# Opening group of the trunk kernel put under one manual schedule, with a reordered three-term matmul loop and moved constant loads

A Trainium2 kernel in Tile, reviewed for correctness before it was run.

## The reference

~~~python
import math
import jax, jax.numpy as jnp
from jax import lax
import numpy as np
D_MODEL = 2048
BATCH = 1
SEQ = 256
DEPTH = 2
N_MIXERS = 2
N_HEADS = 8
HEAD_DIM_QK = 128
HEAD_DIM_V = 256
Q_BLOCK = 128
D_RNN = D_MODEL
N_RNN_BLOCKS = 8
RNN_BLOCK = D_RNN // N_RNN_BLOCKS
CONV_WIDTH = 4
RG_C = 8.0
D_FF = 4 * D_MODEL
D_PLE = 256
N_ATTN = (DEPTH + 1) // 2
N_REC = DEPTH // 2
EPS = 1e-6
kernel_name = 'hybrid_diffattn_rglru_sqrelu_ple'
def rmsnorm(x, g):
    xf = x.astype(jnp.float32)
    y = xf * lax.rsqrt(jnp.mean(xf * xf, axis=-1, keepdims=True) + EPS)
    return (y * g.astype(jnp.float32)).astype(x.dtype)
def lambda_init(layer_idx):
    return 0.8 - 0.6 * math.exp(-0.3 * layer_idx)
def diff_attention(xn, w_qkv, g_q, g_k, lam_q1, lam_k1, lam_q2, lam_k2, g_sub, w_o, lam0):
    B, S, _ = xn.shape
    nq = N_HEADS * 2 * HEAD_DIM_QK
    qkv = xn @ w_qkv
    q, k, v = jnp.split(qkv, [nq, 2 * nq], axis=-1)
    q = rmsnorm(q.reshape(B, S, N_HEADS, 2, HEAD_DIM_QK), g_q)
    k = rmsnorm(k.reshape(B, S, N_HEADS, 2, HEAD_DIM_QK), g_k)
    v = v.reshape(B, S, N_HEADS, HEAD_DIM_V)
    lam = (jnp.exp(jnp.sum(lam_q1.astype(jnp.float32) * lam_k1.astype(jnp.float32)))
           - jnp.exp(jnp.sum(lam_q2.astype(jnp.float32) * lam_k2.astype(jnp.float32)))
           + lam0)
    slopes = jnp.exp2(-8.0 * jnp.arange(1, N_HEADS + 1, dtype=jnp.float32) / N_HEADS)
    scale = HEAD_DIM_QK ** -0.5
    n_blk = S // Q_BLOCK
    qb = q.reshape(B, n_blk, Q_BLOCK, N_HEADS, 2, HEAD_DIM_QK).transpose(1, 0, 2, 3, 4, 5)
    k_pos = jnp.arange(S)
    def block(args):
        q_blk, start = args
        s = jnp.einsum('bqhcd,bkhcd->bhcqk', q_blk, k,
                       preferred_element_type=jnp.float32) * scale
        q_pos = start + jnp.arange(Q_BLOCK)
        dist = (q_pos[:, None] - k_pos[None, :]).astype(jnp.float32)
        s = s - slopes[None, :, None, None, None] * dist
        s = jnp.where(dist >= 0, s, -jnp.inf)
        pr = jax.nn.softmax(s, axis=-1)
        attn = pr[:, :, 0] - lam * pr[:, :, 1]
        return jnp.einsum('bhqk,bkhd->bqhd', attn, v,
                          preferred_element_type=jnp.float32)
    o = lax.map(block, (qb, jnp.arange(n_blk) * Q_BLOCK))
    o = o.transpose(1, 0, 2, 3, 4).reshape(B, S, N_HEADS, HEAD_DIM_V)
    o = rmsnorm(o, g_sub) * (1.0 - lam0)
    return o.reshape(B, S, N_HEADS * HEAD_DIM_V).astype(xn.dtype) @ w_o
def rglru_block(xn, w_in, conv_w, conv_b, w_ga, b_ga, w_gx, b_gx, lam, w_o):
    B, S, _ = xn.shape
    u = xn @ w_in
    gate, xr = jnp.split(u, 2, axis=-1)
    y = jax.nn.gelu(gate, approximate=True)
    xc = lax.conv_general_dilated(
        xr, conv_w[:, None, :].astype(xr.dtype), window_strides=(1,),
        padding=[(CONV_WIDTH - 1, 0)], dimension_numbers=('NWC', 'WIO', 'NWC'),
        feature_group_count=D_RNN) + conv_b
    xb = xc.reshape(B, S, N_RNN_BLOCKS, RNN_BLOCK)
    r = jax.nn.sigmoid((jnp.einsum('bsni,nij->bsnj', xb, w_ga).reshape(B, S, D_RNN)
                        + b_ga).astype(jnp.float32))
    ig = jax.nn.sigmoid((jnp.einsum('bsni,nij->bsnj', xb, w_gx).reshape(B, S, D_RNN)
                         + b_gx).astype(jnp.float32))
    log_a = -RG_C * r * jax.nn.softplus(-lam.astype(jnp.float32))
    a = jnp.exp(log_a)
    b = jnp.sqrt(-jnp.expm1(2.0 * log_a)) * (ig * xc.astype(jnp.float32))
    def combine(left, right):
        a1, b1 = left
        a2, b2 = right
        return a1 * a2, a2 * b1 + b2
    _, h = lax.associative_scan(combine, (a, b), axis=1)
    return (h.astype(xn.dtype) * y) @ w_o
def sqrelu_mlp(xn, w_up, w_down):
    return jnp.square(jax.nn.relu(xn @ w_up)) @ w_down
def setup_inputs(seed: int = 0) -> dict:
    key = jax.random.key(seed)
    ks = jax.random.split(key, 32)
    f32 = jnp.float32
    D, H, DK, DV = D_MODEL, N_HEADS, HEAD_DIM_QK, HEAD_DIM_V
    def nrm(k, shape, scale):
        return jax.random.normal(k, shape, f32) * scale
    def gain(k, shape):
        return 1.0 + 0.05 * jax.random.normal(k, shape, f32)
    a_c = jax.random.uniform(ks[20], (N_REC, D_RNN), f32, 0.9, 0.999)
    s = a_c ** (1.0 / RG_C)
    lam_rec = jnp.log(s) - jnp.log1p(-s)
    return {
        'x': jax.random.normal(ks[0], (BATCH, SEQ, D), f32),
        'p': jax.random.normal(ks[1], (DEPTH, BATCH, SEQ, D_PLE), f32),
        'g_mix': gain(ks[2], (DEPTH, D)),
        'g_mlp': gain(ks[3], (DEPTH, D)),
        'g_ple': gain(ks[4], (DEPTH, D)),
        'w_qkv': nrm(ks[5], (N_ATTN, D, 4 * H * DK + H * DV), D ** -0.5),
        'g_q': gain(ks[6], (N_ATTN, DK)),
        'g_k': gain(ks[7], (N_ATTN, DK)),
        'lam_q1': nrm(ks[8], (N_ATTN, DK), 0.1),
        'lam_k1': nrm(ks[9], (N_ATTN, DK), 0.1),
        'lam_q2': nrm(ks[10], (N_ATTN, DK), 0.1),
        'lam_k2': nrm(ks[11], (N_ATTN, DK), 0.1),
        'g_sub': gain(ks[12], (N_ATTN, DV)),
        'w_o_attn': nrm(ks[13], (N_ATTN, H * DV, D), (H * DV) ** -0.5),
        'w_in_rec': nrm(ks[14], (N_REC, D, 2 * D_RNN), D ** -0.5),
        'conv_w': nrm(ks[15], (N_REC, CONV_WIDTH, D_RNN), CONV_WIDTH ** -0.5),
        'conv_b': nrm(ks[16], (N_REC, D_RNN), 0.01),
        'w_gate_a': nrm(ks[17], (N_REC, N_RNN_BLOCKS, RNN_BLOCK, RNN_BLOCK), RNN_BLOCK ** -0.5),
        'b_gate_a': nrm(ks[18], (N_REC, D_RNN), 0.01),
        'w_gate_x': nrm(ks[19], (N_REC, N_RNN_BLOCKS, RNN_BLOCK, RNN_BLOCK), RNN_BLOCK ** -0.5),
        'b_gate_x': nrm(ks[21], (N_REC, D_RNN), 0.01),
        'lam_rec': lam_rec,
        'w_o_rec': nrm(ks[22], (N_REC, D_RNN, D), D_RNN ** -0.5),
        'w_up': nrm(ks[23], (DEPTH, D, D_FF), D ** -0.5),
        'w_down': nrm(ks[24], (DEPTH, D_FF, D), D_FF ** -0.5),
        'w_ple_proj': nrm(ks[25], (DEPTH, D_PLE, D), D_PLE ** -0.5),
        'w_ple_gate': nrm(ks[26], (DEPTH, D, D), D ** -0.5),
    }
def reference(x, p, g_mix, g_mlp, g_ple, w_qkv, g_q, g_k, lam_q1, lam_k1, lam_q2,
              lam_k2, g_sub, w_o_attn, w_in_rec, conv_w, conv_b, w_gate_a, b_gate_a,
              w_gate_x, b_gate_x, lam_rec, w_o_rec, w_up, w_down, w_ple_proj,
              w_ple_gate):
    h = x
    for i in range(DEPTH):
        xn = rmsnorm(h, g_mix[i])
        j = i // N_MIXERS
        if i % N_MIXERS == 0:
            mix = diff_attention(xn, w_qkv[j], g_q[j], g_k[j], lam_q1[j], lam_k1[j],
                                 lam_q2[j], lam_k2[j], g_sub[j], w_o_attn[j],
                                 lambda_init(i))
        else:
            mix = rglru_block(xn, w_in_rec[j], conv_w[j], conv_b[j], w_gate_a[j],
                              b_gate_a[j], w_gate_x[j], b_gate_x[j], lam_rec[j],
                              w_o_rec[j])
        h = h + mix
        h = h + sqrelu_mlp(rmsnorm(h, g_mlp[i]), w_up[i], w_down[i])
        ple_gate = jax.nn.sigmoid(rmsnorm(h, g_ple[i]) @ w_ple_gate[i])
        h = h + ple_gate * (p[i] @ w_ple_proj[i])
    return h
_drawn_inputs = setup_inputs
def setup_inputs(seed=0):
    import zlib
    import numpy as np
    out = dict(_drawn_inputs(seed))
    spreads = {}
    factors = {'g_ple': 7.817, 'conv_b': 4.552, 'b_gate_a': 64.0, 'b_gate_x': 30.094}
    for name, (base, spread) in spreads.items():
        noise = np.random.default_rng([zlib.crc32(name.encode()), seed]).standard_normal(out[name].shape)
        drawn = base * np.exp(spread * noise) if base else spread * noise
        out[name] = __import__('jax').numpy.asarray(drawn.astype(out[name].dtype))
    for name, factor in factors.items():
        out[name] = (out[name] * factor).astype(out[name].dtype)
    return out
~~~

## The kernel before

This version passed the check below.

Parts that the change does not touch are left out, as marked.

~~~python
import math
from contextlib import ExitStack
import concourse.bass as bass
import concourse.tile as tile
from concourse import mybir
from concourse.masks import make_identity
from concourse._compat import with_exitstack
F32 = mybir.dt.float32
F32R = mybir.dt.float32r
AF = mybir.ActivationFunctionType
ALU = mybir.AluOpType
AX = mybir.AxisListType
ENG = mybir.EngineType
PSUM = bass.MemoryType.PSUM
P = 128
D = 2048
SEQ = 256
NT = SEQ // P
NH = 8
DK = 128
DV = 256
DFF = 4 * D
DPLE = 256
NB = 512
EPS = 1e-6
KT_D = D // P
KC = 4
SK = 2
W_RAW = 3
W_SPLIT = 4
GW_AT = 2
GELU_C = math.sqrt(2.0 / math.pi)
NEG = -3.0e38
def lambda_init(i):
    return 0.8 - 0.6 * math.exp(-0.3 * i)
class Chunk:
    ring = 0
    def __init__(self, src, nk):
        self.nk, self.raw, self.pre = nk, None, None
        self.pieces = [(lambda raw: raw[:, :nk], src)]
class Sub:
    own, blocks, form = None, None, None
    def __init__(self, chunk, k0):
        self.chunk, self.k0, self.hi, self.lo = chunk, k0, None, None
class Group:
    def __init__(self, w, k0, nk, n0, lhs, evict, flip=False):
        self.lhs, self.evict, self.nk, self.flip, self.subs, self.pre = lhs, evict, nk, flip, [], {}
        for c in range(0, nk, KC):
            n = min(KC, nk - c)
            r0 = (k0 + c) * P
            src = w[r0 : r0 + n * P, n0 : n0 + NB].rearrange("(c p) n -> p c n", p=P)
            ch = Chunk(src, n)
            self.subs += [Sub(ch, s) for s in range(0, n, SK)]
S3, S1, S2, S4, X11, X12, X22, X21 = range(8)
FORMS = (
# ... lines 56 to 58 left out
SUMS = {"U1": ("W11", "W12"), "T2": ("U1", "W22"), "T4": ("T2", "W21"), "T3": ("W12", "W22")}
BT = 4
class Batch:
    def __init__(self, seven, hi, lo):
        self.seven, self.hi, self.lo = seven, hi, lo
    def lhs(self, kt, t):
        return self.form(kt // 2, ((X11, X12), (X21, X22))[t][kt % 2])
    def form(self, j, f):
        f -= 0 if self.seven else X11
        return self.hi[:, j, f], self.lo[:, j, f]
class Blocks:
    def __init__(self, w, b, n0):
        r0 = b * BT * P
        rows = w[r0 : r0 + BT * P].rearrange("(c p) n -> p c n", p=P)
        self.chunks = [Chunk(rows[:, :, n0 + i * NB : n0 + (i + 1) * NB], BT) for i in range(2)]
        for c in self.chunks:
            c.ring = 1
        self.sums = {}
    def of(self, name):
        if name in self.sums:
            return self.sums[name]
        return self.chunks[int(name[2]) - 1].raw[:, int(name[1]) - 1 :: 2]
class SevenGroup:
    flip = False
    def __init__(self, w, batches, n0, hid, middle, evict):
        self.hid, self.middle, self.evict, self.subs, self.pre = hid, middle, evict, [], {}
        self.what = []
        for b, seven in batches:
            bl = Blocks(w, b, n0)
            if seven:
                for i, (form, _, _) in enumerate(FORMS):
                    s = Sub(bl.chunks[0 if form in ("W11", "W21") else 1], 0)
                    s.blocks, s.form = bl, i
                    self.subs.append(s)
                    self.what.append((b, i, None))
            else:
                for n in range(2):
                    for j in range(BT // SK):
                        self.subs.append(Sub(bl.chunks[n], j * SK))
                        self.what.append((b, None, (n, j)))
        self.first, self.last = {}, {}
        for i, (_, form, nj) in enumerate(self.what):
            for k in [FORMS[form][2]] if nj is None else self.plain(nj[0]):
                self.first.setdefault(k, i)
                self.last[k] = i
        self.mid = max(self.last[k] for k in ("P1", "P5", "P6", "P7"))
    @staticmethod
    def plain(n):
        return (("P2", "P4"), ("P3", "Z"))[n]
    def products(self, i, s):
        b, form, nj = self.what[i]
        x, out = self.hid[b], []
        if nj is None:
            _, f, k = FORMS[form]
            for j in range(2):
                out.append((k,) + x.form(j, f) + (s.hi[:, j], s.lo[:, j]))
        else:
            n, j = nj
            for t in range(NT):
                for kk in range(SK):
                    out.append((self.plain(n)[t],) + x.lhs(2 * j + kk, t) + (s.hi[:, kk], s.lo[:, kk]))
        res = []
        for n, o in enumerate(out):
            k = o[0]
            same = [m for m, q in enumerate(out) if q[0] == k]
            res.append(o + (self.first[k] == i and n == same[0], self.last[k] == i and n == same[-1]))
        return res
@with_exitstack
def trunk_kernel(ctx: ExitStack, tc, a, out):
    nc = tc.nc
    cp = ctx.enter_context(tc.tile_pool(name="cp", bufs=1))
    wraw = ctx.enter_context(tc.tile_pool(name="wraw", bufs=W_RAW))
    wsp = ctx.enter_context(tc.tile_pool(name="wsp", bufs=W_SPLIT))
    xp = ctx.enter_context(tc.tile_pool(name="xp", bufs=2))
    wk = ctx.enter_context(tc.tile_pool(name="wk", bufs=2))
    def t4(shape, dtype=F32):
        return wk.tile(shape, dtype, tag="t4", name="t4", bufs=3)
    def v4(shape, dtype=F32):
        return wk.tile(shape, dtype, tag="v4", name="v4", bufs=2)
    def t2(shape, dtype=F32):
        return wk.tile(shape, dtype, tag="t2", name="t2", bufs=3)
    def t1(shape, dtype=F32):
        return wk.tile(shape, dtype, tag="t1", name="t1", bufs=3)
    def big(shape, dtype=F32):
        return wk.tile(shape, dtype, tag="big", name="big", bufs=4)
    sm = ctx.enter_context(tc.tile_pool(name="sm", bufs=4))
    ps_acc = ctx.enter_context(tc.tile_pool(name="ps_acc", bufs=6, space=PSUM))
    ps_tp = ctx.enter_context(tc.tile_pool(name="ps_tp", bufs=2, space=PSUM))
    def psum(shape):
        return ps_acc.tile(shape, F32, tag="acc", name="acc")
    x = a["x"][0]
    p = a["p"]
    o_v = out[0].rearrange("(t p) d -> p t d", p=P)
    state = {"tick": 0}
    pending = []
    def defer(delay, fn):
        pending.append((state["tick"] + delay, len(pending), fn))
    def run_due(everything=False):
        while True:
            due = [e for e in pending if everything or e[0] <= state["tick"]]
            if not due:
                return
            for e in due:
                pending.remove(e)
                e[2]()
    h = cp.tile([P, NT, D], F32, name="h")
    x_v = x.rearrange("(t p) d -> p t d", p=P)
    def load_x(c0, n):
        nc.sync.dma_start(h[:, :, c0 : c0 + n], x_v[:, :, c0 : c0 + n])
    ident = cp.tile([P, P], F32, name="ident")
    make_identity(nc, ident)
    mhalf = cp.tile([P, 8], F32, name="mhalf")
    nc.gpsimd.memset(mhalf, -0.5)
    rows_g = t1([P, P])
    rows_a = t1([P, P])
    rows_b = t1([P, P])
    def vec_rows(v):
        return v.rearrange("l (c q) -> (l c) q", q=P)
    def load_rows(rows, names, queue=nc.gpsimd):
        at = 0
        for nm in names:
            v = vec_rows(a[nm]) if nm != "conv_w" else vec_rows(a[nm][0])
            queue.dma_start(rows[at : at + v.shape[0]], v)
            at += v.shape[0]
        return at
    def columns(rows, cols):
        n = cols.shape[1]
        tp = ps_tp.tile([P, NB], F32, name="tp")
        nc.tensor.transpose(tp[:, :n], rows[:n], ident[:n, :n])
        nc.vector.tensor_copy(cols, tp[:, :n])
    G_MIX, G_MLP, G_PLE = 0, 32, 64
    ng, na, nv = 32, 68, 128
    cols_g = cp.tile([P, ng], F32, name="cols_g")
    cols_a = cp.tile([P, na], F32, name="cols_a")
    cols_b = cp.tile([P, nv], F32, name="cols_b")
    load_rows(rows_g, ("g_mix",), nc.scalar)
    warm = sm.tile([P, 8], F32, name="warm", bufs=1)
    def gain(i):
        return cols_g[:, i : i + 1] if i < ng else cols_a[:, i - ng : i - ng + 1]
    g_sub = cols_a[:, 66:68]
    conv_w = cols_b[:, 0:64]
    conv_b = cols_b[:, 64:80]
    b_ga = cols_b[:, 80:96]
    b_gx = cols_b[:, 96:112]
    lam_r = cols_b[:, 112:128]
    LAM0 = lambda_init(0)
    gqs = cp.tile([P, 1], F32, name="gqs")
    gks = cols_a[:, 65:66]
    gss = cp.tile([P, 2], F32, name="gss")
    neg_lam = cp.tile([P, 1], F32, name="neg_lam")
    mtab = cp.tile([P, NT, SEQ], F32, name="mtab")
    def const_loads():
        load_rows(rows_a, ("g_mlp", "g_ple", "g_q", "g_k", "g_sub"))
        load_rows(rows_b, ("conv_w", "conv_b", "b_gate_a", "b_gate_x", "lam_rec"))
    def const_columns():
        columns(rows_a, cols_a)
        columns(rows_b, cols_b)
        nc.vector.tensor_scalar_mul(gqs, cols_a[:, 64:65], DK**-0.5)
        nc.vector.tensor_scalar_mul(gss, g_sub, 1.0 - LAM0)
    def lam_setup():
        lamv = t2([P, 4, DK])
        for i, nm in enumerate(("lam_q1", "lam_k1", "lam_q2", "lam_k2")):
            nc.gpsimd.dma_start(lamv[:, i], a[nm][0].partition_broadcast(P))
        def finish():
            lamm = t1([P, 2, DK])
            nc.vector.tensor_tensor(lamm, lamv[:, 0::2], lamv[:, 1::2], op=ALU.mult)
            lams = sm.tile([P, 2], F32, name="lams", bufs=1)
            nc.vector.tensor_reduce(lams, lamm, axis=AX.X, op=ALU.add)
            lame = sm.tile([P, 2], F32, name="lame", bufs=1)
            nc.scalar.activation(lame, lams, AF.Exp)
            nc.vector.tensor_tensor(neg_lam, lame[:, 1:2], lame[:, 0:1], op=ALU.subtract)
            nc.vector.tensor_scalar(neg_lam, neg_lam, LAM0, None, op0=ALU.subtract)
        defer(4, finish)
    def mask_setup():
        nc.gpsimd.iota(
            mtab, pattern=[[-P, NT], [1, SEQ]], base=0, channel_multiplier=-1, allow_small_or_imprecise_dtypes=True
        )
        nc.gpsimd.affine_select(
            mtab, mtab, pattern=[[P, NT], [-1, SEQ]], compare_op=ALU.is_ge, fill=NEG, base=0, channel_multiplier=1
        )
    sp8 = cp.tile([P, 16], F32, name="sp8")
    nsp8 = cp.tile([P, 16], F32, name="nsp8")
    def softplus_setup():
        def t(nm):
            return sm.tile([P, 16], F32, name=nm, bufs=1)
# ... lines 244 to 258 left out
        nc.vector.tensor_scalar_mul(nsp8, ser, -8.0)
    def mm3(ps, lh, ll, rh, rl, start, stop):
        nc.tensor.matmul(ps, lhsT=lh, rhs=rh, start=start, stop=False)
        nc.tensor.matmul(ps, lhsT=lh, rhs=rl, start=False, stop=False)
        nc.tensor.matmul(ps, lhsT=ll, rhs=rh, start=False, stop=stop)
    def split(hi, lo, src):
        nc.scalar.copy(hi, src)
        nc.vector.tensor_tensor(lo, src, hi.bitcast(F32), op=ALU.subtract)
    def split_scaled(hi, lo, src, scale):
        nc.scalar.activation(hi, src, AF.Copy, scale=scale)
        nc.vector.scalar_tensor_tensor(lo, in0=src, scalar=scale, in1=hi.bitcast(F32), op0=ALU.mult, op1=ALU.subtract)
    def rstd(ss, n, width, name):
        m = sm.tile([P, n], F32, name=name + "_m")
        nc.gpsimd.tensor_scalar(m, ss, 1.0 / width, EPS, op0=ALU.mult, op1=ALU.add)
        r = sm.tile([P, n], F32, name=name + "_r")
        nc.gpsimd.tensor_tensor(r, m, mhalf[:, :n], op=ALU.pow)
        return r
    def x32(shape):
        return xp.tile(shape, F32R, tag="x32", name="x32")
    class Operand:
        def __init__(self, hi, lo):
            self.hi, self.lo = hi, lo
        def lhs(self, kt, t):
            return self.hi[:, kt, t * P : (t + 1) * P], self.lo[:, kt, t * P : (t + 1) * P]
    class Wide(Operand):
        def __init__(self):
            self.both = x32([P, KT_D, 2, SEQ])
            self.hi, self.lo = self.both[:, :, 0], self.both[:, :, 1]
    class Norm(Wide):
        def __init__(self, gcol):
            super().__init__()
            self.g = gcol
            self.ss = sm.tile([P, NT, D // NB], F32, name="n_ss", bufs=2)
            self.r = self.r2 = None
        def stat(self, nb):
            for t in range(NT):
# ... lines 295 to 298 left out
            if nb == D // NB - 1:
                tot = sm.tile([P, NT], F32, name="n_tot", bufs=2)
                nc.vector.tensor_reduce(tot, self.ss, axis=AX.X, op=ALU.add)
                self.r = rstd(tot, NT, D, "n")
                self.r2 = sm.tile([P, NT], F32, name="n_r2", bufs=2)
                nc.gpsimd.tensor_tensor(self.r2, self.r, self.r, op=ALU.mult)
        def transpose(self, nb, b):
            tp = ps_tp.tile([P, 2, SEQ], F32, name="tp")
            k0 = nb * 4 + b * 2
            for i in range(2):
                for t in range(NT):
                    nc.tensor.transpose(
                        tp[:, i, t * P : (t + 1) * P], h[:, t, (k0 + i) * P : (k0 + i + 1) * P], ident
                    )
            for i in range(2):
                split_scaled(self.hi[:, k0 + i], self.lo[:, k0 + i], tp[:, i], gain(self.g + k0 + i))
        def rt(self, t):
            return self.r[:, t : t + 1]
        def feed(self, nb):
            self.stat(nb)
            for b in range(2):
                defer(1 + b, lambda b=b: self.transpose(nb, b))
    def stream(groups):
        subs = [s for g in groups for s in g.subs]
        chunks = []
        for s in subs:
            if not any(c is s.chunk for c in chunks[-2:]):
                chunks.append(s.chunk)
        cidx = {id(c): i for i, c in enumerate(chunks)}
        done = {"load": 0, "split": 0}
        turn = {"raw": 0, "split": 0}
        def load_to(i):
            while done["load"] < min(i + 1, len(chunks)):
                c = chunks[done["load"]]
                turn["raw"] += c.ring
                if c.ring and turn["raw"] % (W_RAW + 1) == 0:
                    c.raw = big([P, KC, NB])
                else:
                    c.raw = wraw.tile([P, KC, NB], F32, name="w_raw")
                if c.pre is not None:
                    c.pre()
                for dst, src in c.pieces:
                    if callable(src):
                        src()
                    else:
                        nc.sync.dma_start(dst(c.raw), src)
                done["load"] += 1
        def split_form(s):
            bl = s.blocks
            src = bl.of(FORMS[s.form][0])
            nc.scalar.copy(s.hi, src)
            after = FORMS[s.form + 1][0] if s.form + 1 < len(FORMS) else None
            if after in SUMS:
                load_to(cidx[id(bl.chunks[1])])
                one, two = (bl.of(nm) for nm in SUMS[after])
                bl.sums[after] = t4([P, SK, NB])
                nc.vector.tensor_tensor(bl.sums[after], one, two, op=ALU.add)
            nc.vector.tensor_tensor(s.lo, src, s.hi.bitcast(F32), op=ALU.subtract)
        def split_to(i):
            while done["split"] < min(i + 1, len(subs)):
                s = subs[done["split"]]
                load_to(cidx[id(s.chunk)])
                if s.own is not None:
                    s.own(s)
                else:
                    turn["split"] += s.chunk.ring
                    at = turn["split"] % (W_SPLIT + 2) if s.chunk.ring else 2
                    if at == 0:
                        s.hi, s.lo = (v4([P, SK, NB], F32R) for _ in range(2))
                    elif at == 1:
                        both = big([P, 2, SK, NB], F32R)
                        s.hi, s.lo = both[:, 0], both[:, 1]
                    else:
                        s.hi = wsp.tile([P, SK, NB], F32R, name="w_hi")
                        s.lo = wsp.tile([P, SK, NB], F32R, name="w_lo")
                    if s.blocks is None:
                        split(s.hi, s.lo, s.chunk.raw[:, s.k0 : s.k0 + SK])
                    else:
                        split_form(s)
                done["split"] += 1
        j = 0
        for g in groups:
            seven = isinstance(g, SevenGroup)
            if seven:
                acc = {}
            else:
                acc = [psum([P, NB]) for _ in range(4 if g.flip else NT)]
            kt = 0
            for i, s in enumerate(g.subs):
                load_to(cidx[id(s.chunk)] + W_RAW - 1)
                if i in g.pre:
                    g.pre[i](split_to)
                split_to(j + W_SPLIT - 1)
                j += 1
                if s.own is not None:
                    continue
                if seven:
                    prods = g.products(i, s)
                    for q in prods:
                        if q[0] not in acc:
                            acc[q[0]] = ps_tp.tile([P, NB], F32, name="tp") if q[0] in ("P3", "Z") else psum([P, NB])
                    for k, lh, ll, rh, rl, first, last in prods:
                        nc.tensor.matmul(acc[k], lhsT=lh, rhs=rh, start=first, stop=False)
                        nc.tensor.matmul(acc[k], lhsT=ll, rhs=rh, start=False, stop=False)
                    for k, lh, ll, rh, rl, first, last in prods:
                        nc.tensor.matmul(acc[k], lhsT=lh, rhs=rl, start=False, stop=last)
                    if i == g.mid:
                        g.middle(acc)
                elif g.flip:
                    x = g.lhs()
                    for f in range(4):
                        fs = slice(f * P, (f + 1) * P)
                        for kk in range(SK):
                            k = kt + kk
                            parts = [
                                (acc[f][:, :SEQ], s.lo[:, kk, fs], x.hi[:, k]),
                                (acc[f], s.hi[:, kk, fs], x.both[:, k].rearrange("p a t -> p (a t)")),
                            ]
                            if k == 0:
                                parts.reverse()
                            for n, (o, lh, rh) in enumerate(parts):
                                nc.tensor.matmul(
                                    o, lhsT=lh, rhs=rh, start=k == 0 and n == 0, stop=k == g.nk - 1 and n == 1
                                )
                else:
                    for t in range(NT):
                        for kk in range(SK):
                            k = kt + kk
                            lh, ll = g.lhs(k, t)
                            mm3(acc[t], lh, ll, s.hi[:, kk], s.lo[:, kk], k == 0, k == g.nk - 1)
                kt += SK
                state["tick"] += 1
                run_due()
            g.evict(acc)
        run_due(everything=True)
    groups = []
    pT = {}
    def p_setup(l):
        p_sb = t2([P, NT, DPLE])
        nc.gpsimd.dma_start(p_sb, p[l, 0].rearrange("(t q) d -> q t d", q=P))
        pT[l] = Operand(*(wk.tile([P, 2, SEQ], F32R, name="pT" + c, bufs=1) for c in "hl"))
        def transpose():
            tp = ps_tp.tile([P, 2, SEQ], F32, name="tp")
            for k in range(2):
                for t in range(NT):
                    nc.tensor.transpose(tp[:, k, t * P : (t + 1) * P], p_sb[:, t, k * P : (k + 1) * P], ident)
            split(pT[l].hi, pT[l].lo, tp)
        defer(4, transpose)
    n0 = Norm(G_MIX)
    attnT = [[big([P, 4, 3, P], F32R) for _ in range(2)] for _ in range(2)]
    qk = {}
    def qk_evict(which, hp):
        def evict(acc):
            qn = t4([P, NT, NB])
            for t in range(NT):
                nc.scalar.activation(qn[:, t], acc[t], AF.Copy, scale=n0.rt(t))
            ss = sm.tile([P, NT * 4], F32, name="q_ss")
            for t in range(NT):
                sq = t2([P, 4, DK])
                nc.scalar.activation(sq, acc[t], AF.Square, scale=n0.rt(t))
                nc.vector.tensor_reduce(ss[:, t * 4 : t * 4 + 4], sq, axis=AX.X, op=ALU.add)
            r = rstd(ss, NT * 4, DK, "q")
            def normalize():
                q8 = qn.rearrange("p t (g d) -> p (t g) d", d=DK)
                nc.vector.tensor_tensor(q8, q8, r.unsqueeze(2).broadcast_to([P, NT * 4, DK]), op=ALU.mult)
            defer(1, normalize)
            w = 0 if which == "q" else 2
            def transpose(b):
                if "t" not in qk:
                    qk["t"] = x32([P, 2, 4, 4, SEQ])
                hl = qk["t"][:, hp % 2, :, 2 * b : 2 * b + 2]
                tp = ps_tp.tile([P, 2, SEQ], F32, name="tp")
                for i in range(2):
                    g = 2 * b + i
                    for t in range(NT):
                        nc.tensor.transpose(tp[:, i, t * P : (t + 1) * P], qn[:, t, g * DK : (g + 1) * DK], ident)
                split_scaled(hl[:, w], hl[:, w + 1], tp, gqs if which == "q" else gks)
            for b in range(2):
                defer(3 + b, lambda b=b: transpose(b))
            if which == "k":
                defer(5, lambda: scores(hp))
        return evict
    def softmax(ps, heads, t, nk):
        n = len(heads)
        s = t2([P, n, 2, nk])
        for i, hd in enumerate(heads):
            nc.vector.scalar_tensor_tensor(
                s[:, i],
                in0=mtab[:, t, :nk].unsqueeze(1).broadcast_to([P, 2, nk]),
                scalar=2.0 ** -(hd + 1),
                in1=ps[:, i],
# ... lines 490 to 493 left out
        nm = sm.tile([P, 2 * n], F32, name="nm")
        nc.vector.tensor_reduce(nm, s2, axis=AX.X, op=ALU.max)
        nc.vector.tensor_scalar_mul(nm, nm, -1.0)
        z = sm.tile([P, n, 2], F32, name="z")
# ... lines 498 to 501 left out
        nc.vector.tensor_scalar_mul(z[:, :, 1], z[:, :, 1], neg_lam)
        at = t1([P, n, nk])
        for i in range(n):
            nc.vector.tensor_scalar_mul(s[:, i, 1], s[:, i, 1], z[:, i, 1:2])
# ... lines 506 to 509 left out
    def scores(hp):
        qkv = qk["t"][:, hp % 2]
        q, k = Operand(qkv[:, 0], qkv[:, 1]), Operand(qkv[:, 2], qkv[:, 3])
        heads = (2 * hp, 2 * hp + 1)
        at0, at1 = [], [None, None]
        def dot(ps, g, t, nk):
            ts = slice(t * P, (t + 1) * P)
            mm3(ps, q.hi[:, g, ts], q.lo[:, g, ts], k.hi[:, g, :nk], k.lo[:, g, :nk], True, True)
        def late(i):
            ps = psum([P, 1, 2, SEQ])
# ... lines 520 to 528 left out
        def transpose(i):
            tp = ps_tp.tile([P, 4, P], F32, name="tp")
            nc.tensor.transpose(tp[:, 0], at0[0][:, i], ident)
            nc.tensor.transpose(tp[:, 1], at1[i][:, 0, :P], ident)
            nc.tensor.transpose(tp[:, 2], at1[i][:, 0, P:], ident)
            hd = heads[i]
            split(attnT[hd // 4][0][:, hd % 4], attnT[hd // 4][1][:, hd % 4], tp[:, :3])
        early()
        defer(1, lambda: late(0))
        defer(2, lambda: late(1))
        defer(4, lambda: transpose(0))
        defer(5, lambda: transpose(1))
    def v_evict(hp):
        def evict(acc):
            vh = v4([P, NT, NB], F32R)
            vl = v4([P, NT, NB], F32R)
            for t in range(NT):
                split_scaled(vh[:, t], vl[:, t], acc[t], n0.rt(t))
            on = t4([P, NT, 2, DV])
            def pv(t):
                ps = psum([P, 2, DV])
                for i in range(2):
                    hd = 2 * hp + i
                    blocks = [(0, 0)] if t == 0 else [(1, 0), (2, 1)]
                    for n, (b, kt) in enumerate(blocks):
                        vs = slice(i * DV, (i + 1) * DV)
                        ah, al = (at[:, hd % 4, b] for at in attnT[hd // 4])
                        mm3(ps[:, i], ah, al, vh[:, kt, vs], vl[:, kt, vs], n == 0, n == len(blocks) - 1)
                ss = sm.tile([P, 2], F32, name="o_ss")
                for i in range(2):
# ... lines 559 to 561 left out
                def scale():
                    for i in range(2):
                        nc.vector.tensor_scalar_mul(on[:, t, i], ps[:, i], r[:, i : i + 1])
                defer(1, scale)
            def transpose(i):
                tp = ps_tp.tile([P, 2, SEQ], F32, name="tp")
                for hf in range(2):
                    for t in range(NT):
                        nc.tensor.transpose(
                            tp[:, hf, t * P : (t + 1) * P], on[:, t, i, hf * P : (hf + 1) * P], ident
                        )
# ... lines 573 to 580 left out
    def add_to_h(acc, nb, scale):
        for t in range(NT):
# ... lines 583 to 585 left out
            else:
                nc.vector.scalar_tensor_tensor(
                    hb, in0=acc[t], scalar=scale()[:, t : t + 1], in1=hb, op0=ALU.mult, op1=ALU.add
                )
    def residual_evict(nb, norm, scale=None):
        def evict(acc):
            add_to_h(acc, nb, scale)
            if norm is not None:
# ... lines 594 to 612 left out
    NBT = DFF // (BT * P)
    SLOTS = 4
    def is_seven(b):
        return b % 2 == 0
    def mlp(l, norm_in, norm_out):
# ... lines 618 to 626 left out
        def up_evict(b):
            def evict(acc):
                hid[b] = bt = batch(b)
                fs = []
# ... lines 631 to 662 left out
        def down(half, bs):
# ... lines 664 to 666 left out
            def middle(acc):
# ... lines 668 to 672 left out
                for k, o in (("M", "M"), ("N", "B")):
                    nc.vector.scalar_tensor_tensor(
                        keep[k], in0=acc["P5"], scalar=-1.0, in1=keep[o], op0=ALU.mult, op1=ALU.subtract
                    )
            def evict(acc):
                r2 = norm_in().r2
                for t, n, ps, other in ((0, 0, "P2", "P1"), (1, 0, "P4", "B"), (0, 1, "P3", "M"), (1, 1, "Z", "N")):
# ... lines 680 to 693 left out
    def ple(l, norm_in, norm_out):
        pps, sgs = {}, {}
        def pp_evict(nb):
            def evict(acc):
                pps[nb] = v4([P, NT, NB])
                for t in range(NT):
# ... lines 700 to 703 left out
        def gate_evict(nb):
            def evict(acc):
                sgs[nb] = t4([P, NT, NB])
                for t in range(NT):
# ... lines 708 to 746 left out
    def xr_evict(nb):
        half = nb // 2
        def evict(acc):
# ... lines 750 to 758 left out
            def conv(b):
                cs = slice(2 * b, 2 * b + 2)
                tp = ps_tp.tile([P, 2, SEQ], F32, name="tp")
                for i in range(2):
                    for t in range(NT):
                        c0 = (2 * b + i) * P
                        nc.tensor.transpose(tp[:, i, t * P : (t + 1) * P], xr[:, t, c0 : c0 + P], ident)
                nc.scalar.copy(xt[:, cs, 3:], tp)
                for i in range(2):
# ... lines 768 to 778 left out
            def gates(c):
# ... lines 780 to 785 left out
                for g in range(2):
                    for k in range(2):
                        e = n * 4 + g * 2 + k
                        mm3(ps[:, g], gh[:, e, js], gl[:, e, js], xch[:, 2 * n + k], xcl[:, 2 * n + k], k == 0, k == 1)
                r, th, hx = rg["r"][:, cc], rg["th"][:, cc], rg["h"][half][:, cc]
                nc.scalar.activation(r, ps[:, 0], AF.Sigmoid, bias=b_ga[:, ct : ct + 1])
# ... lines 792 to 795 left out
            for b in range(2):
                defer(1 + b, lambda b=b: conv(b))
            for c in range(4):
                defer(4 + c, lambda c=c: gates(c))
            if nb % 2 == 1:
                for n, fn in enumerate(recur(half)):
                    defer(9 + n, fn)
        return evict
    def recur(half):
        def decay(q):
# ... lines 806 to 834 left out
    def gelu_evict(nb):
        def evict(acc):
            y = t4([P, NT, NB])
            for t in range(NT):
                rt = n_mix1().rt(t)
                g = t2([P, NB])
                nc.scalar.activation(g, acc[t], AF.Copy, scale=rt)
                z = t2([P, NB])
                nc.scalar.activation(z, acc[t], AF.Square, scale=rt)
                nc.scalar.activation(z, z, AF.Copy, scale=0.044715, bias=1.0)
                nc.vector.tensor_tensor(z, z, g, op=ALU.mult)
                nc.scalar.activation(z, z, AF.Tanh, scale=GELU_C)
                nc.vector.scalar_tensor_tensor(y[:, t], in0=z, scalar=1.0, in1=g, op0=ALU.add, op1=ALU.mult)
            def transpose(b):
                tp = ps_tp.tile([P, 2, SEQ], F32, name="tp")
                for i in range(2):
                    for t in range(NT):
                        c0 = (2 * b + i) * P
                        nc.tensor.transpose(tp[:, i, t * P : (t + 1) * P], y[:, t, c0 : c0 + P], ident)
                ks = slice(nb * 4 + 2 * b, nb * 4 + 2 * b + 2)
                hk = rg["h"][nb // 2][:, (nb % 2) * 4 + 2 * b : (nb % 2) * 4 + 2 * b + 2]
                hy = t2([P, 2, SEQ])
                nc.vector.scalar_tensor_tensor(hy, in0=tp, scalar=0.5, in1=hk, op0=ALU.mult, op1=ALU.mult)
                split(yT().hi[:, ks], yT().lo[:, ks], hy)
            for b in range(2):
                defer((4 if nb % 2 else 6) + b, lambda b=b: transpose(b))
        return evict
    def gate_chunk(nb):
        ch = Chunk(None, KC)
        v = lambda raw: raw.rearrange("p k n -> p (k n)").rearrange("p (n g k j) -> p n g k j", n=2, g=2, k=2)
        ch.pieces = [
            (
                lambda raw, n=n, g=g: v(raw)[:, n, g],
                a[nm][0, 2 * nb + n].rearrange("(k q) j -> q k j", q=P),
            )
            for g, nm in enumerate(("w_gate_a", "w_gate_x"))
            for n in range(2)
        ]
        subs = [Sub(ch, k) for k in range(0, KC, SK)]
        def own(s):
            es = slice(2 * s.k0, 2 * s.k0 + 4)
            gh, gl = gate_weights()
            split(gh[:, es], gl[:, es], s.chunk.raw[:, s.k0 : s.k0 + SK].rearrange("p k (e j) -> p (k e) j", e=2))
        for s in subs:
            s.own = own
        return subs
    rec = [Group(w_in, 0, KT_D, D + nb * NB, lambda kt, t: n_mix1().lhs(kt, t), xr_evict(nb)) for nb in range(4)]
    rec += [Group(w_in, 0, KT_D, nb * NB, lambda kt, t: n_mix1().lhs(kt, t), gelu_evict(nb)) for nb in range(4)]
    rec = [rec[i] for i in (0, 1, 4, 2, 5, 3, 6, 7)]
    for nb, at in enumerate((1, 2, 4, 6)):
        g = rec[at]
        s0, s1 = gate_chunk(nb)
        g.subs = g.subs[:GW_AT] + [s0] + g.subs[GW_AT : GW_AT + 2] + [s1] + g.subs[GW_AT + 2 :]
    groups.extend(rec)
    n_mlp1 = later(lambda: Norm(G_MLP + 16))
    for nb in range(4):
        groups.append(Group(a["w_o_rec"][0], 0, KT_D, nb * NB, lambda kt, t: yT().lhs(kt, t), residual_evict(nb, n_mlp1)))
    n_ple1 = later(lambda: Norm(G_PLE + 16))
    mlp(1, n_mlp1, n_ple1)
    ple(1, n_ple1, None)
    first = groups[0]
    chunks = [first.subs[i].chunk for i in range(0, len(first.subs), KC // SK)]
    w0 = w_qkv[: KC * P, :NB].rearrange("(c p) n -> p c n", p=P)
    chunks[0].pieces = []
    for k in range(0, KC, SK):
        chunks[0].pieces += [
            (None, lambda k=k: load_x(k * P, SK * P)),
            (lambda raw, k=k: raw[:, k : k + SK], w0[:, k : k + SK]),
        ]
    for i in range(1, 4):
        chunks[i].pre = lambda i=i: load_x(i * NB, NB)
    def feed_x(i):
        n0.transpose(i // 2, i % 2)
        if i % 2 == 1:
            n0.stat(i // 2)
    first.pre = {i: (lambda _, i=i: feed_x(i + 1)) for i in range(7)}
    def begin(split_to):
        with tc.manual_schedule(engines={ENG.DVE, ENG.Activation, ENG.PE}):
            nc.scalar.activation(warm, mhalf, AF.Copy)
            columns(rows_g, cols_g)
            for i in range(2):
                feed_x(i)
                split_to(i)
    first.pre[0] = begin
    defer(1, const_loads)
    defer(3, mask_setup)
    defer(5, const_columns)
    defer(9, lam_setup)
    defer(12, softplus_setup)
    defer(40, lambda: p_setup(0))
    stream(groups)
_INS = [
    "x", "p", "g_mix", "g_mlp", "g_ple", "w_qkv", "g_q", "g_k", "lam_q1", "lam_k1", "lam_q2", "lam_k2", "g_sub",
    "w_o_attn", "w_in_rec", "conv_w", "conv_b", "w_gate_a", "b_gate_a", "w_gate_x", "b_gate_x", "lam_rec", "w_o_rec",
    "w_up", "w_down", "w_ple_proj", "w_ple_gate",
]
_OUTS = [((1, SEQ, D), "float32")]
def kernel(**inputs):
    import numpy as _np
    import concourse.bacc as _bacc
    import concourse.tile as _tile
    from concourse import mybir as _mybir
    from concourse.bass_utils import run_bass_kernel_spmd as _run
    nc = _bacc.Bacc("TRN2", target_bir_lowering=False, num_devices=1)
    arrays, args = {}, {}
    for name in _INS:
        v = _np.ascontiguousarray(inputs[name])
        arrays[f"in_{name}_dram"] = v
        args[name] = nc.dram_tensor(f"in_{name}_dram", v.shape, _mybir.dt.from_np(v.dtype), kind="ExternalInput").ap()
    shape, dtype = _OUTS[0]
    out = nc.dram_tensor("out_0_dram", shape, _mybir.dt.from_np(_np.dtype(dtype)), kind="ExternalOutput").ap()
    with _tile.TileContext(nc) as tc:
        trunk_kernel(tc, args, out)
    r = _run(nc, [arrays], core_ids=[0])
    return r.results[0]["out_0_dram"]
~~~

## The change

The change brings the first weight group up faster. All of its transposes, splits, matmuls and norm statistics go into one `opening` routine, in a hand-fixed order on the Vector, Scalar and Tensor engines. Loads of `x` and of the first weights are cut into pieces of two K-tiles, so that each step waits only for what it needs. The three-term product moves into `plain`, which groups the `s.hi` products before the `s.lo` products and finishes row tile 0 before row tile 1 on the last step. Constant rows move to the sync queue and are loaded and transposed a little later, which leaves the start of the kernel to the critical path.

~~~diff
--- before.py
+++ after.py
@@ -173,9 +173,9 @@
     rows_a = t1([P, P])
     rows_b = t1([P, P])
     def vec_rows(v):
         return v.rearrange("l (c q) -> (l c) q", q=P)
-    def load_rows(rows, names, queue=nc.gpsimd):
+    def load_rows(rows, names, queue=nc.sync):
         at = 0
         for nm in names:
             v = vec_rows(a[nm]) if nm != "conv_w" else vec_rows(a[nm][0])
             queue.dma_start(rows[at : at + v.shape[0]], v)
@@ -375,16 +375,48 @@
                         split(s.hi, s.lo, s.chunk.raw[:, s.k0 : s.k0 + SK])
                     else:
                         split_form(s)
                 done["split"] += 1
+        def plain(g, acc, s, kt):
+            last = kt + SK == g.nk
+            both = [(t, kk) for t in range(NT) for kk in range(SK)]
+            for ts in [(0,), (1,)] if last else [(0, 1)]:
+                here = [e for e in both if e[0] in ts]
+                for t, kk in here:
+                    lh, ll = g.lhs(kt + kk, t)
+                    nc.tensor.matmul(acc[t], lhsT=lh, rhs=s.hi[:, kk], start=kt + kk == 0, stop=False)
+                    nc.tensor.matmul(acc[t], lhsT=ll, rhs=s.hi[:, kk], start=False, stop=False)
+                for t, kk in here:
+                    lh, _ = g.lhs(kt + kk, t)
+                    nc.tensor.matmul(acc[t], lhsT=lh, rhs=s.lo[:, kk], start=False, stop=last and kk == SK - 1)
+        def opening(g, acc):
+            n = len(g.subs)
+            with tc.manual_schedule(engines={ENG.DVE, ENG.Activation, ENG.PE}):
+                g.begin()
+                split_to(0)
+                for i, s in enumerate(g.subs):
+                    load_to(cidx[id(s.chunk)] + W_RAW - 1)
+                    if i + 1 < n:
+                        g.feed(i + 1)
+                    plain(g, acc, s, i * SK)
+                    split_to(i + 1 + int(i == n - 2) + 2 * int(i == n - 1))
+                    if i + 1 < n:
+                        g.stats(i + 1)
+                    state["tick"] += 1
+                    run_due()
         j = 0
         for g in groups:
             seven = isinstance(g, SevenGroup)
             if seven:
                 acc = {}
             else:
                 acc = [psum([P, NB]) for _ in range(4 if g.flip else NT)]
             kt = 0
+            if g is groups[0]:
+                opening(g, acc)
+                j = len(g.subs)
+                g.evict(acc)
+                continue
             for i, s in enumerate(g.subs):
                 load_to(cidx[id(s.chunk)] + W_RAW - 1)
                 if i in g.pre:
                     g.pre[i](split_to)
@@ -420,13 +452,9 @@
                                 nc.tensor.matmul(
                                     o, lhsT=lh, rhs=rh, start=k == 0 and n == 0, stop=k == g.nk - 1 and n == 1
                                 )
                 else:
-                    for t in range(NT):
-                        for kk in range(SK):
-                            k = kt + kk
-                            lh, ll = g.lhs(k, t)
-                            mm3(acc[t], lh, ll, s.hi[:, kk], s.lo[:, kk], k == 0, k == g.nk - 1)
+                    plain(g, acc, s, kt)
                 kt += SK
                 state["tick"] += 1
                 run_due()
             g.evict(acc)
@@ -893,33 +921,26 @@
     mlp(1, n_mlp1, n_ple1)
     ple(1, n_ple1, None)
     first = groups[0]
     chunks = [first.subs[i].chunk for i in range(0, len(first.subs), KC // SK)]
-    w0 = w_qkv[: KC * P, :NB].rearrange("(c p) n -> p c n", p=P)
-    chunks[0].pieces = []
-    for k in range(0, KC, SK):
-        chunks[0].pieces += [
-            (None, lambda k=k: load_x(k * P, SK * P)),
-            (lambda raw, k=k: raw[:, k : k + SK], w0[:, k : k + SK]),
-        ]
-    for i in range(1, 4):
-        chunks[i].pre = lambda i=i: load_x(i * NB, NB)
-    def feed_x(i):
-        n0.transpose(i // 2, i % 2)
-        if i % 2 == 1:
-            n0.stat(i // 2)
-    first.pre = {i: (lambda _, i=i: feed_x(i + 1)) for i in range(7)}
-    def begin(split_to):
-        with tc.manual_schedule(engines={ENG.DVE, ENG.Activation, ENG.PE}):
-            nc.scalar.activation(warm, mhalf, AF.Copy)
-            columns(rows_g, cols_g)
-            for i in range(2):
-                feed_x(i)
-                split_to(i)
-    first.pre[0] = begin
-    defer(1, const_loads)
-    defer(3, mask_setup)
-    defer(5, const_columns)
+    for i, c in enumerate(chunks):
+        src = w_qkv[i * KC * P : (i + 1) * KC * P, :NB].rearrange("(c p) n -> p c n", p=P)
+        c.pieces = []
+        for k in range(0, KC, SK):
+            c.pieces += [
+                (None, lambda k=i * KC + k: load_x(k * P, SK * P)),
+                (lambda raw, k=k: raw[:, k : k + SK], src[:, k : k + SK]),
+            ]
+    def begin():
+        nc.scalar.activation(warm, mhalf, AF.Copy)
+        columns(rows_g, cols_g)
+        first.feed(0)
+    first.begin = begin
+    first.feed = lambda i: n0.transpose(i // 2, i % 2)
+    first.stats = lambda i: n0.stat(i // 2) if i % 2 == 1 else None
+    defer(1, mask_setup)
+    defer(5, const_loads)
+    defer(10, const_columns)
     defer(9, lam_setup)
     defer(12, softplus_setup)
     defer(40, lambda: p_setup(0))
     stream(groups)
~~~

## The check

The check is the build for the chip, then a run in the instruction-level simulator with its race detector on. The run must end, and the outputs must be finite and agree with the reference within bounds. The ways it can end:

A. it passes
B. a data race: two accesses to the same memory (SBUF, PSUM or DRAM) that nothing orders, a PSUM bank conflict among them
C. a semaphore race: a wait that different increments can meet, or an increment or clear that is not ordered with a wait and can change what the wait sees
D. deadlock or hang: instructions wait on each other for ever, whether the build finds the cycle, the simulator stops, or the run times out
E. NaN or inf turns up in an output or on the way
F. wrong values: finite, but they differ from the reference by more than the check allows
G. a read of memory that was never written or still holds another tile's data, or an access out of bounds
H. the build refuses the kernel: no space, an operand or instruction that the hardware rules do not allow, or a check of the builder such as low-precision accumulation
I. the chip stops the program with an error

## The review, before the run

**Who writes `h`, and when (least trust).** `h` is a one-buffer tile. Its first writer is `load_x`, which runs only as a callable piece inside `load_to`. No visible line loads `x` anywhere else.

In the old loop, `load_to(cidx[id(s.chunk)] + W_RAW - 1)` ran first and `g.pre[i](split_to)` second. The DMAs for `h` columns 0..511 and beyond were therefore traced before `begin` transposed them.

In the new code `stream` reaches `opening(g, acc)` with `done["load"] == 0`. `opening` then traces `g.begin()`, `split_to(0)`, and only after that the loop with `load_to`. `begin` ends in `first.feed(0)`, which is `n0.transpose(0, 0)`. That call issues four PE transposes of `h[:, t, 0:128]` and `h[:, t, 128:256]`.

The first `load_to` comes one statement later, inside `split_to(0)`. Dependencies follow trace order, so there is no read-after-write edge from the DMA to these transposes. At best there is a write-after-read edge that makes `load_x(0, 256)` wait for them. The manual schedule keeps PE in this order and cannot repair it.

The transposes therefore read a tile that nothing has written, and which may not even have a slot, since slots come at first write. If the read executed, K-tiles 0 and 1 of `n0.hi` and `n0.lo` would be NaN, and so would both accumulators of group 0. Later feeds are fine: `feed(i + 1)` follows a `load_to` covering chunk `(i + 1) // 2`.

**Weight slots.** `w_raw` has 3 slots. Chunk 3 is loaded at i=2 after subs 0 and 1 are split. Chunk 4 is loaded at i=4 after subs 2 and 3, and chunk 5 at i=6 after subs 4 and 5. Safe.

`w_hi` and `w_lo` have 4 slots each. Subs 7 and 8 are split after `plain(6)` and reuse the slots of 3 and 4. Subs 9 and 10 are split after `plain(7)` and reuse 5 and 6. Group 1 starts with `j = 8` and splits sub 11 into slot 7's place. Safe.

**PSUM.** `acc[0]` and `acc[1]` each fill one bank of 512 fp32. The Trainium skill's page "PSUM — Partial Sum Buffer" says a starting matmul clears the written bits of its whole bank in the quadrants it touches, so interleaving the two row tiles is harmless. `start` is set only on the first hi·hi product per `t`. `stop` is set on the last hi·lo product per `t`. `nk == 2` also works. Each transpose tile in `ps_tp` is consumed at once, so two buffers are enough.

**Loads.** The default arguments `k=i * KC + k` and `k=k` bind correctly. The sixteen pieces cover `x` columns 0..2047 and the four weight chunks at `:NB`.

**Statistics.** `stats(7)` at i=6 sets `n0.r` before `g.evict` reads it. The Pool work inside `rstd` is outside the listed engines but has ordinary dependencies.

**Constants.** The opening ends at tick 8. `const_loads` is at 5 and `const_columns` at 10. The first reader of `gqs` is the q transpose at tick 11. `lam_setup` at 9 finishes at 13, while `scores(0)` comes at about 21. `softplus_setup` at 12 follows `cols_b`. `rows_a` and `rows_b` have their own `t1` slots. Loading them from the sync queue is a plain copy. Safe.

**Numerics.** The same three products are summed in another order. No concern.

The remaining doubt is how the unwritten read is reported: as a read of unwritten memory, as NaN, or as a builder refusal or scheduling cycle over a tile with no slot.

Chances: A 4%, B 2%, C 1%, D 8%, E 15%, F 2%, G 57%, H 10%, I 1%.

Forecast: G

## The result

The version produced NaN or inf.

~~~text
NonfiniteError: tp_115 has 32768 nan elements, 100%
~~~

## The repair

A later version passed the same check. Against the failing version:

~~~diff
--- before.py
+++ after.py
@@ -384,18 +384,19 @@
                 for t, kk in here:
                     lh, ll = g.lhs(kt + kk, t)
                     nc.tensor.matmul(acc[t], lhsT=lh, rhs=s.hi[:, kk], start=kt + kk == 0, stop=False)
                     nc.tensor.matmul(acc[t], lhsT=ll, rhs=s.hi[:, kk], start=False, stop=False)
                 for t, kk in here:
                     lh, _ = g.lhs(kt + kk, t)
                     nc.tensor.matmul(acc[t], lhsT=lh, rhs=s.lo[:, kk], start=False, stop=last and kk == SK - 1)
         def opening(g, acc):
             n = len(g.subs)
+            load_to(W_RAW - 1)
             with tc.manual_schedule(engines={ENG.DVE, ENG.Activation, ENG.PE}):
                 g.begin()
                 split_to(0)
                 for i, s in enumerate(g.subs):
                     load_to(cidx[id(s.chunk)] + W_RAW - 1)
                     if i + 1 < n:
                         g.feed(i + 1)
                     plain(g, acc, s, i * SK)
                     split_to(i + 1 + int(i == n - 2) + 2 * int(i == n - 1))
~~~

## Why

**The fault is trace order: the first transposes of `h` are issued before the loads that fill it.** `h` is a one-buffer tile of pool `cp`. Among the printed lines its only loader is `load_x`. That function runs as a callable piece of a chunk, `(None, lambda k=i * KC + k: load_x(k * P, SK * P))`, and so only inside `load_to`.

The failing `opening` traces, in this order:

1. `g.begin()`, which runs `columns(rows_g, cols_g)` and then `first.feed(0)`, that is `n0.transpose(0, 0)`. With `k0 = 0` this issues four PE transposes that read `h[:, t, 0:128]` and `h[:, t, 128:256]`.
2. `split_to(0)`, whose `load_to(cidx[id(s.chunk)])` is the first call of `load_to` in `stream`. It traces `load_x(0, 256)` and `load_x(256, 256)`.
3. The loop, with its look-ahead `load_to(cidx[id(s.chunk)] + W_RAW - 1)`.

Dependencies are taken from the order of tracing. When step 1 was traced, `h` had no writer, so the transposes got no wait on a DMA. The manual schedule then kept PE in that order. The version before did the opposite: `load_to` came first in the loop body and `g.pre[i](split_to)` after it.

**The message fits by size.** The simulator fills memory that was never written with NaN, and the transposes carry that data into `tp`, so the results are NaN. The `tp` tile has 128 × 2 × 256 = 65,536 elements, and one transpose writes 128 × 128 = 16,384. `split_scaled(self.hi[:, k0 + i], self.lo[:, k0 + i], tp[:, i], ...)` reads `tp[:, i]`, which is 128 × 256 = 32,768 elements. That is the reported count, and 100% of them are NaN because both row tiles `t` of that K-tile were unwritten. `columns(rows_g, cols_g)` reads only 128 × 32 = 4,096 elements, so its read does not fit.

**The repair is one line**, `load_to(W_RAW - 1)`, placed before the manual schedule and so before `g.begin()`. With `W_RAW = 3` it traces chunks 0, 1 and 2. Their pieces load `h` columns 0 to 1535 and fill exactly the three `w_raw` slots. The transposes of `h` in `begin` now follow a writer of their columns and get a true read-after-write wait. This cures the fault rather than silencing the check, because real data reaches the transposes.

The loop's own `load_to` then finds nothing to do at i=0 and i=1, and loads chunk 3 at i=2 as before. `feed(i + 1)` was already behind its loads in the failing version, so only `feed(0)` was exposed. For that call, `load_to(0)` would be enough (not run).

Nothing else differs between the failing and the passing version. The new `plain` loop, the sync-queue constants and the moved `defer` ticks therefore play no part in the fault.

**Not settled.** The message does not say which K-tile or which engine's instruction raised it, and the number in `tp_115` cannot be counted from the printed code. The run also does not show how `h`, read before its first write, came to have an address.

## On a chip

Yes, it would do harm: no wait ties the first transposes to the DMA, so PE would read whatever the bytes of `h` held, and K-tiles 0 and 1 of the first normalised operand would be wrong, with nothing in the kernel to report it. This rests on the code and on dependencies following trace order; the NaN itself is the simulator's fill, and nothing shown says what those bytes hold on a chip.

## The review in hindsight

The review found the cause. The deciding step was: "The first `load_to` comes one statement later, inside `split_to(0)`." It also limited the damage correctly to `feed(0)`, and stated that K-tiles 0 and 1 "would be NaN".

It then chose another letter, G at 57% against E at 15%. It left open "how the unwritten read is reported", although the code helps to decide that. `h` is a single tile with one buffer in pool `cp`, and no printed line makes another tile of that name there, so its bytes do not belong to an earlier tile of the same slot. Memory that was never written the simulator fills with NaN. Here the PE transposes' read went through, and the fill showed up one step later, at the consumer of `tp`. Following the NaN from the transpose into `split_scaled` could have moved weight to E.

Its worry that `h` might have no slot, and the 10% on a build refusal that went with it, did not come about: the build went through.

## What to carry to other kernels

When a prologue is moved out of a loop, list the first reader of each tile and check that its load is traced earlier, above all when the load hides in a lazy helper or a callback. A scheduler that derives waits from trace order cannot order a read after a write that is traced later, and a manual schedule only preserves the mistake. In this simulator, a PE transpose's read of a tile that was never written showed up as NaN in the next buffer, here a PSUM tile, so for such a read match the reported element count to the consumer's operand and walk back one step.
